# A change to a kernel

A Trainium2 kernel in raw Bass. Each change is traced through the code before it is run; then its result is given, and at the end why.

## The inputs

From the reference program:

~~~python
D_MODEL = 1024
BATCH = 1
SEQ = 512
DEPTH = 1
DEC_BATCH = 1
DEC_SEQ = 1024
PAST_LEN = 128
D_RWKV = 512
RWKV_HEAD = 64
RWKV_HEADS = D_RWKV // RWKV_HEAD
W_LORA = 32
A_LORA = 32
G_LORA = 96
GN_EPS = 64e-5
C_CONV = 512
CONV_W = 31
LN_EPS = 1e-5
N_BRANCHES = 2
N_EXPERTS = 16
D_FF_EXPERT = 1024
CAPACITY_FACTOR = 2
RMS_EPS = 1e-6
RWKV_COLS = 3 * D_RWKV + 2 * W_LORA + 2 * A_LORA + G_LORA
IN_COLS = RWKV_COLS + 2 * C_CONV + N_BRANCHES * D_MODEL
kernel_name = "hybrid_rwkv7_conformer_ec_moe_encoder"
_drawn_inputs = setup_inputs
def setup_inputs(seed: int = 0) -> dict:
    key = jax.random.key(seed)
    ks = jax.random.split(key, 32)
    L, D, E, F = DEPTH, D_MODEL, N_EXPERTS, D_FF_EXPERT
    f32 = jnp.float32
    nrm = lambda k, shape, s: jax.random.normal(k, shape, f32) * s
    return {
        "x_prompt": nrm(ks[0], (BATCH, SEQ, D), 1.0),
        "x_sample": nrm(ks[1], (DEC_BATCH, DEC_SEQ, D), 1.0),
        "norm_mix": 1.0 + nrm(ks[2], (L, D), 0.05),
        "w_in": nrm(ks[3], (L, D, IN_COLS), D ** -0.5),
        "shift_mu_prev": jax.random.uniform(ks[4], (L, RWKV_COLS), f32, 0.0, 0.5),
        "shift_mu_next": jax.random.uniform(ks[5], (L, RWKV_COLS), f32, 0.0, 0.5),
        "decay_w0": jax.random.uniform(ks[6], (L, 2, D_RWKV), f32, -5.0, -1.0),
        "decay_up": nrm(ks[7], (L, 2, W_LORA, D_RWKV), 0.1),
        "iclr_a0": nrm(ks[8], (L, 2, D_RWKV), 0.1),
        "iclr_up": nrm(ks[9], (L, 2, A_LORA, D_RWKV), 0.1),
        "gate_up": nrm(ks[10], (L, G_LORA, D_RWKV), G_LORA ** -0.5),
        "k_k": 0.85 + nrm(ks[11], (L, D_RWKV), 0.05),
        "k_a": 1.0 + nrm(ks[12], (L, D_RWKV), 0.05),
        "r_k": nrm(ks[13], (L, RWKV_HEADS, RWKV_HEAD), 0.1),
        "lnx_w": 1.0 + nrm(ks[14], (L, D_RWKV), 0.05),
        "lnx_b": nrm(ks[15], (L, D_RWKV), 0.02),
        "w_o_rwkv": nrm(ks[16], (L, D_RWKV, D), D_RWKV ** -0.5),
        "dw_kernel": nrm(ks[17], (L, CONV_W, C_CONV), CONV_W ** -0.5),
        "dw_bias": nrm(ks[18], (L, C_CONV), 0.02),
        "conv_ln_w": 1.0 + nrm(ks[19], (L, C_CONV), 0.05),
        "conv_ln_b": nrm(ks[20], (L, C_CONV), 0.02),
        "w_o_conv": nrm(ks[21], (L, C_CONV, D), C_CONV ** -0.5),
        "w_out": nrm(ks[22], (L, D, D), D ** -0.5),
        "norm_ffn": 1.0 + nrm(ks[23], (L, D), 0.05),
        "router_w": nrm(ks[24], (L, D, E), D ** -0.5),
        "router_b": nrm(ks[25], (L, E), 0.01),
        "exp_w_gate": nrm(ks[26], (L, E, D, F), D ** -0.5),
        "exp_w_up": nrm(ks[27], (L, E, D, F), D ** -0.5),
        "exp_w_down": nrm(ks[28], (L, E, F, D), F ** -0.5),
        "norm_final": 1.0 + nrm(ks[29], (D,), 0.05),
    }
def setup_inputs(seed=0):
    import zlib
    import numpy as np
    out = dict(_drawn_inputs(seed))
    spreads = {}
    factors = {'decay_up': 4.592,
     'iclr_a0': 3.725,
     'k_k': 3.644,
     'k_a': 2.898,
     'lnx_w': 3.434,
     'lnx_b': 7.835,
     'dw_bias': 4.051,
     'conv_ln_b': 5.72,
     'router_b': 25.484,
     'conv_ln_w': 3.485,
     'norm_ffn': 2.703}
    for name, (base, spread) in spreads.items():
        noise = np.random.default_rng([zlib.crc32(name.encode()), seed]).standard_normal(out[name].shape)
        drawn = base * np.exp(spread * noise) if base else spread * noise
        out[name] = __import__('jax').numpy.asarray(drawn.astype(out[name].dtype))
    for name, factor in factors.items():
        out[name] = (out[name] * factor).astype(out[name].dtype)
    return out
~~~

## The kernel

This version passes the check below. Parts that the changes do not touch are left out, as marked.

~~~python
import numpy as np
import concourse.bass as bass
from concourse import mybir
from contextlib import ExitStack
F32 = mybir.dt.float32
U32 = mybir.dt.uint32
F32R = mybir.dt.float32r
ALU = mybir.AluOpType
ACT = mybir.ActivationFunctionType
AXIS = mybir.AxisListType
P = 128
D = 1024
KD = D // P
T_PROMPT, T_SAMPLE = 512, 1024
T = T_PROMPT + T_SAMPLE
BLK = 512
NB = T // BLK
DR = 512
HEADS, HD = 8, 64
# ... lines 20 to 23 left out
CC = 512
CT = CC // P
TAPS = 31
PAD = TAPS // 2
E = 16
FF = 1024
CAP = [2 * T_PROMPT // E, 2 * T_SAMPLE // E]
# ... lines 31 to 35 left out
N_CONV, N_GATE, N_TILES = 2 * CT, 2 * KD, 38
# ... lines 37 to 41 left out
for _name, _n in (("norm_mix", KD), ("norm_ffn", KD), ("mu_prev", 14), ("mu_next", 14), ("k_k", HP), ("k_a", HP), ("r_k", HP),
                  ("decay_w0", 2 * HP), ("iclr_a0", 2 * HP), ("dw_bias", CT), ("conv_ln_w", CT), ("conv_ln_b", CT),
                  ("dw_kernel", CT * TAPS)):
# ... lines 45 to 61 left out
    def put(name, value, at=0):
# ... lines 63 to 71 left out
        after = t[:, None] > t[None, :] if d == 0 else t[:, None] < t[None, :]
# ... lines 73 to 113 left out
def allocate(nc, ctx, g):
# ... lines 115 to 119 left out
    def con(name, at=0, n=None, rows=slice(0, P)):
# ... lines 121 to 127 left out
    g.conv_dram = nc.dram_tensor("conv_dram", (P, CT, T), F32).ap()
# ... lines 129 to 148 left out
    for hp, at in enumerate(GROUP_AT):
# ... lines 150 to 156 left out
def small_units():
    units = {}
    for s in range(N_TILES):
# ... lines 160 to 162 left out
        if last is not None:
            for n in range(3):
                units[s, 4 + n] = ("turn", last, n)
            if last % 2 == 1:
                units[s, 7] = ("bonus", last // 2, 0)
# ... lines 168 to 172 left out
def taps_at(s):
    for i, at in enumerate(GROUP_AT):
        n = s - at - 5
        if 0 <= n:
            first = [0, 3, 7, 11, 15, 19, 23, 27, 31] if i < CT - 1 else [0, 3, 7, 11, 15, 20, 26, 31]
            if n + 1 < len(first):
                return [(i, tap) for tap in range(first[n], first[n + 1])]
# ... lines 180 to 195 left out
    at = i % 2 if d == 0 else 1 - i % 2
# ... lines 197 to 218 left out
    e.masks, at = place(WORK_KEY, [P, N_CON_ALL - N_CON])
# ... lines 220 to 222 left out
    e.decay, at = place(at, [HD, 2, NCH, HP, 2])
# ... lines 224 to 226 left out
    e.GB, at = several(at, [P, BASE, BASE], 2)
    e.XB, at = several(at, [P, BASE, 2, BASE], 2)
    (e.outer, e.outer_v), at = several(at, [P, BASE, BASE], 2)
# ... lines 230 to 234 left out
    at = WORK_CIN
# ... lines 236 to 239 left out
    at = WORK_CONV
# ... lines 241 to 243 left out
def scan_front(nc, a, g):
# ... lines 245 to 255 left out
    def mk(name, at=0, n=None):
# ... lines 257 to 290 left out
    def products(pe, d, j, first, second):
# ... lines 292 to 294 left out
        for hp in L4:
            for r in ROWS:
                if d == 0:
                    nc.tensor.matmul(bank[first][r, hp * P:(hp + 1) * P], KB[d][u][r, hp, 1, c],
                                     AR[d][u][r, hp, :, c], start=True, stop=True)
                else:
                    nc.tensor.matmul(bank[first][r, hp * P:hp * P + CH], KB[d][u][r, hp, 1, c],
# ... lines 302 to 328 left out
        for x, n, count, name, at in (((G_, 0, 2, "mask_a", 0), (M_, 1, 1, "mask_b", 0)) if d == 0 else
                                      ((RB_, 0, 1, "mask_a", 3 * HD), (M_, 1, 2, "mask_b", 2 * HD))):
# ... lines 331 to 335 left out
    def masked_c(dve, d, j, pair):
        dve.wait_ge(e.m_c[1], j + 1)
        lo = pair[0]
        src = banks[HD:P, lo:lo + 2, d * HP * CH:(d + 1) * HP * CH]
# ... lines 340 to 355 left out
        tt = nc.vector.tensor_tensor
# ... lines 357 to 370 left out
def project(nc, a, g, block, e):
    with ExitStack() as ctx:
# ... lines 373 to 417 left out
        m_rate, m_keys, m_values, m_bonus, m_turn = (
            sem(f"p_m_{n}") for n in ("rate", "keys", "values", "bonus", "turn"))
        a_rate, a_exp, a_square, a_norm, a_bonus, a_stage = (
            sem(f"p_a_{n}") for n in ("rate", "exp", "square", "norm", "bonus", "stage"))
# ... lines 422 to 427 left out
        span = lambda t, lo=0, hi=T: g.banks[:, 3 * (t % 2) * BLK + lo:3 * (t % 2) * BLK + hi]
# ... lines 429 to 450 left out
        def emptied(u):
# ... lines 452 to 454 left out
            if kind == "bonus":
# ... lines 456 to 549 left out
        def _(pe):
# ... lines 551 to 564 left out
            def first(t, b, k):
# ... lines 566 to 595 left out
            def bonus(q, out):
# ... lines 597 to 611 left out
            def values(hp, b, out):
                pe.wait_ge(shifted, 3 * hp + 4)
                for n in range(4):
                    lo = b * BLK + n * P
                    mm = nc.tensor.transpose(out[:, n * P:(n + 1) * P], val[:, lo:lo + P], g.c("ident"))
                mm.then_inc(m_values, 1)
            def unit(u):
# ... lines 619 to 624 left out
                elif kind == "bonus":
                    bonus(n, out)
# ... lines 627 to 635 left out
            for b in range(NB):
                for t in range(2):
                    if b == 0:
                        pe.wait_ge(w_split, t + 1)
                    for k in range(KD):
                        if t == 0:
                            split_in(b, k)
                        mm = first(t, b, k)
# ... lines 644 to 724 left out
        def _(act):
# ... lines 726 to 728 left out
            def high(t):
                act.wait_ge(w_in, 16 * (t + 1))
                if t >= 2:
                    act.wait_ge(projected, t - 1)
                nc.scalar.activation(w_high[t % 2][:], w[:], ACT.Copy).then_inc(w_high_done, 1)
# ... lines 734 to 742 left out
            def h_top(b, lo, hi):
                for n in range(lo, hi):
# ... lines 745 to 749 left out
            high(0)
# ... lines 751 to 754 left out
            high(1)
# ... lines 756 to 772 left out
            def merge_gate(t, n):
                act.wait_ge(projected, t + 1)
                act.wait_ge(gate_out, 16 * n)
                act.wait_ge(cin_done, min(n // 3 + 1, CT))
# ... lines 777 to 828 left out
            def bonus(q):
                hp, b = divmod(q, NB)
                act.wait_ge(m_bonus, q + 1)
                nc.scalar.activation(g.bonus[:, 4 * b:4 * b + 4, 2 * hp:2 * hp + 2],
                                     unit_bank(number["bonus", q, 0])[:, 0:8].rearrange("p (n h) -> p n h", h=2),
# ... lines 834 to 861 left out
            for s in range(1, N_TILES + 1):
# ... lines 863 to 869 left out
                if s + 1 < N_TILES:
                    high(s + 1)
# ... lines 872 to 884 left out
                if last is not None:
                    stage(("turn", last, 1))
                    stage(("turn", last, 2))
                    if last % 2 == 1:
                        bonus(last // 2)
# ... lines 890 to 895 left out
                if s == N_TILES - 1:
                    act.wait_ge(conv_out, 16 * CT)
# ... lines 898 to 901 left out
        def _(dve):
# ... lines 903 to 942 left out
            def convolve_in(t, i):
                dve.wait_ge(projected, t + 1)
                dve.wait_ge(gated_done, i + 1)
                for lo, hi, shift in ((0, T_PROMPT, PAD), (T_PROMPT, T, 2 * PAD)):
                    ins = tt(cin[:, lo + shift:hi + shift], span(t, lo, hi), gated[:, lo:hi], ALU.mult)
                ins.then_inc(cin_done, 1)
            def convolve(i, tap):
# ... lines 950 to 958 left out
                else:
                    dve.wait_ge(conv_out, 16 * i)
                    for lo, hi, shift in ((0, T_PROMPT, 0), (T_PROMPT, T, PAD)):
                        ins = stt(conv[:, lo:hi], cin[:, lo + shift + tap:hi + shift + tap], wt,
                                  acc[:, lo + shift:hi + shift], ALU.mult, ALU.add)
                    ins.then_inc(conv_done, 1)
                    dve.wait_ge(conv_done, i + 1)
            def shift(t, tile):
                out, n, at = dest(tile), tile - T_LORA, moved.index(tile)
                dve.wait_ge(own_done, at + 1)
                for lo, hi in GROUPS:
                    ch.count(stt(out[:, lo + 1:hi], span(t, lo, hi - 1), g.v("mu_prev", n), out[:, lo + 1:hi],
                                 ALU.mult, ALU.add))
                ch.wait()
                for lo, hi in GROUPS:
                    ins = stt(out[:, lo:hi - 1], span(t, lo + 1, hi), g.v("mu_next", n), out[:, lo:hi - 1],
# ... lines 975 to 1056 left out
            dve.wait_ge(conv_out, 16 * CT)
# ... lines 1058 to 1061 left out
MIX_ORDER = (1, 2, 0)
MIX_TILES = 2 * KD
QT = BLK // P
def scan(nc, a, g, block, e):
    with ExitStack() as ctx:
# ... lines 1067 to 1088 left out
        yb, vt, sq = in_fe(0, 0), in_fe(1, 0), in_fe(0, 1)
        small = sb("small", [P, 4, QT, HEADS])
        heads = lambda v: v.rearrange("p (h c) -> p h c", c=HD)
        each = lambda v: v.unsqueeze(2).to_broadcast([P, HEADS, HD])
        first_rows = lambda q: slice(MIX_ORDER[0] * BLK + q * P, MIX_ORDER[0] * BLK + (q + 1) * P)
        DONE_AT = MIX_ORDER[0] * BLK // CH + BLK // CH - 1
        c_in, c_added, c_sum, c_mean, c_rooted, c_normed = (
            sem(f"s_c_{n}") for n in ("in", "added", "sum", "mean", "rooted", "normed"))
        ln_in, f_centred, f_squared, f_summed, f_rooted, f_normed, f_extra, f_weighed, f_shifted = (
            sem(f"s_f_{n}") for n in ("ln_in", "centred", "squared", "summed", "rooted", "normed", "extra",
# ... lines 1099 to 1115 left out
        def landed(eng, sem4, d, i, each):
            eng.wait_ge(sem4[d][i % 2], each * (i // 2 + 1))
# ... lines 1118 to 1120 left out
        def _(sp):
# ... lines 1122 to 1180 left out
            def finished(i):
# ... lines 1182 to 1184 left out
                for q in range(QT):
                    if i == 0:
                        sp.wait_ge(c_normed, CT)
                        sp.dma_start(ya[q][:], g.y_dram[0, first_rows(q), :]).then_inc(ya_in, 16)
                    else:
# ... lines 1190 to 1194 left out
                        else:
                            sp.dma_start(vt[q], g.v_tok[first_rows(q), :]).then_inc(vt_in, 16)
            for i in range(NCH):
# ... lines 1198 to 1223 left out
                if i == 2:
                    sp.dma_start(cv[:], g.conv_dram[:, :, MIX_ORDER[0] * BLK:(MIX_ORDER[0] + 1) * BLK]).then_inc(c_in, 16)
# ... lines 1226 to 1460 left out
        def _(pool):
# ... lines 1462 to 1492 left out
            def shift(q):
                pool.wait_ge(f_extra, q + 1)
                tt(vt[q], vt[q], lnb[:], ALU.add).then_inc(f_shifted, 1)
# ... lines 1496 to 1525 left out
        def _(dve):
# ... lines 1527 to 1569 left out
            def conv(i):
# ... lines 1571 to 1575 left out
                if i == 6:
                    ch.wait()
                    for k in range(CT):
# ... lines 1579 to 1590 left out
                if i == 11:
                    dve.wait_ge(c_rooted, 2)
                    for k in range(CT):
# ... lines 1594 to 1602 left out
            def centre(q):
# ... lines 1604 to 1606 left out
                ch.link(nc.vector.tensor_reduce(small[:, 0, q, :], heads(ya[q][:]), AXIS.X, ALU.add))
                stt(heads(ya[q][:]), each(small[:, 0, q, :]), -1.0 / HD, heads(ya[q][:]), ALU.mult, ALU.add)\
                    .then_inc(f_centred, 1)
            def variance(q):
                dve.wait_ge(f_squared, q + 1)
                nc.vector.tensor_reduce(small[:, 1, q, :], heads(sq[q]), AXIS.X, ALU.add).then_inc(f_summed, 1)
            def extra(q):
                dve.wait_ge(vt_in, 16 * QT)
                tt(heads(vt[q]), heads(vt[q]), each(g.bonus[:, QT * MIX_ORDER[0] + q, :]), ALU.mult).then_inc(f_extra, 1)
            def normalise():
                dve.wait_ge(f_rooted, 1)
                ch.link(nc.vector.reciprocal(small[:, 3, :, :], small[:, 2, :, :]))
                for q in range(QT):
                    tt(heads(ya[q][:]), heads(ya[q][:]), each(small[:, 3, q, :]), ALU.mult).then_inc(f_normed, 1)
            def joined(q):
                dve.wait_ge(f_weighed, q + 1)
                dve.wait_ge(f_shifted, q + 1)
                tt(ya[q][:], ya[q][:], vt[q], ALU.add)
            def aside(i):
# ... lines 1626 to 1630 left out
                if i == 21:
                    for q in range(QT):
                        variance(q)
                    for q in range(QT):
                        extra(q)
# ... lines 1636 to 1688 left out
def mixing(nc, a, g):
    SLOTS = MIX_TILES * NB
    SEG = 2 * E
    with ExitStack() as ctx:
# ... lines 1693 to 1699 left out
        c_high, c_low = sb("x_c_high", [P, CT, BLK], F32R), sb("x_c_low", [P, CT, BLK], F32R)
# ... lines 1701 to 1705 left out
        sq = [sb(f"x_sq{i}", [P, BLK]) for i in range(CT)]
        ya, lnw, lnb = g.ya, g.lnw, g.lnb
        yb = [sb(f"x_yb{j}", [P, DR]) for j in range(2)]
        vt = [sb(f"x_vt{j}", [P, DR]) for j in range(QT)]
# ... lines 1710 to 1720 left out
        top, top_p = sb("x_top", [48, CAP[1]]), sb("x_top_p", [48, CAP[0]])
        place, place_p = sb("x_place", [48, CAP[1]], U32), sb("x_place_p", [48, CAP[0]], U32)
        first, first_p = sb("x_first", [48, CAP[1]]), sb("x_first_p", [48, 2 * CAP[0]])
        pick, pick_p = sb("x_pick", [48, CAP[1]]), sb("x_pick_p", [48, CAP[0]])
        diff, diff_p = sb("x_diff", [48, CAP[1]]), sb("x_diff_p", [48, CAP[0]])
        rest, rest_p = sb("x_rest", [48, CAP[1]]), sb("x_rest_p", [48, CAP[0]])
        w_in = [sem(f"x_w_in{j}") for j in range(2)]
        g_in, x0_in = [sem(f"x_g_in{j}") for j in range(3)], [sem(f"x_x0_in{j}") for j in range(3)]
        y_in, yb_in = [sem(f"x_y_in{j}") for j in range(QT)], [sem(f"x_yb_in{j}") for j in range(2)]
# ... lines 1730 to 1735 left out
        centred, squared, summed, rooted, normed, extra, done, gate, turned, y_high_done, y_split = (
            sem(f"x_{n}") for n in ("centred", "squared", "summed", "rooted", "normed", "extra", "done", "gate",
# ... lines 1738 to 1750 left out
        tok = lambda n: slice(MIX_ORDER[n] * BLK, (MIX_ORDER[n] + 1) * BLK)
        rows = lambda n, q: slice(MIX_ORDER[n] * BLK + q * P, MIX_ORDER[n] * BLK + (q + 1) * P)
        cols = lambda q: slice(q * P, (q + 1) * P)
        heads = lambda v: v[:].rearrange("p (h c) -> p h c", c=HD)
        each = lambda v: v.unsqueeze(2).to_broadcast([P, HEADS, HD])
# ... lines 1756 to 1764 left out
        later = lambda n, q: QT * (n - 1) + q
# ... lines 1766 to 1768 left out
        with nc.Block() as block:
            @block.sync
            def _(sp):
                def load_w(s):
                    if s >= 2:
                        sp.wait_ge(w_split, s - 1)
                    sp.dma_start(w[s % 2][:], a["w_mix"][s % MIX_TILES, :, :]).then_inc(w_in[s % 2], 16)
# ... lines 1776 to 1786 left out
                def load_y(n, q):
                    sp.wait_ge(turned, later(n, q) + 1)
                    sp.dma_start(ya[q][:], g.y_dram[0, rows(n, q), :]).then_inc(y_in[q], 16)
                    sp.dma_start(vt[q][:], g.v_tok[rows(n, q), :]).then_inc(y_in[q], 16)
                def load_yb(n, q):
                    t = later(n, q)
# ... lines 1793 to 1799 left out
                def load_cv(n):
                    sp.wait_ge(c_split, CT * n)
# ... lines 1802 to 1814 left out
                for s in range(SLOTS):
                    n, j = divmod(s, MIX_TILES)
# ... lines 1817 to 1844 left out
            def _(pool):
                tt = nc.gpsimd.tensor_tensor
                def low(s):
                    pool.wait_ge(w_high_done, s + 1)
                    tt(w_low[s % 2][:], w[s % 2][:], w_high[s % 2][:].bitcast(F32), ALU.subtract).then_inc(w_split, 1)
                def both(n, q):
                    t = later(n, q)
                    pool.wait_ge(y_in[q], 32 * n)
                    pool.wait_ge(yb_in[q % 2], 16 * (t // 2 + 1))
                    tt(ya[q][:], ya[q][:], yb[q % 2][:], ALU.add).then_inc(p_sum, 1)
                def weigh(n, q):
# ... lines 1856 to 1862 stand in the diff
                    tt(c_low[:, i, :], cv[:, i, :], c_high[:, i, :].bitcast(F32), ALU.subtract).then_inc(c_split, 1)
                def x_norm(n, q):
                    t = QT * n + q
                    pool.wait_ge(x_copied, t + 1)
                    pool.wait_ge(inverted, QT * n + 1)
                    pool.wait_ge(h_stored[q % 2], 16 * (t // 2))
                    tt(h[q % 2][:], x_at(n, q), rs[:, 2, q:q + 1].to_broadcast([P, D]), ALU.mult).then_inc(x_scaled, 1)
                    pool.wait_ge(x_scaled, q + 1)
# ... lines 1871 to 1879 left out
                for i in range(CT):
                    conv_low(0, i)
                low(0)
                low(1)
                for s in range(SLOTS):
                    n, j = divmod(s, MIX_TILES)
                    if s >= 1 and s + 1 < SLOTS:
                        low(s + 1)
# ... lines 1888 to 1893 stand in the diff
                        fold_square(j - KD - 1)
                pool.wait_ge(c_in, 48)
                for q in range(QT):
                    x_norm(NB - 1, q)
            @block.tensor
            def _(pe):
                def gate_up(n, q):
                    pe.wait_ge(sg_in, 16 * (n + 1))
# ... lines 1902 to 1920 left out
                def mean(n):
# ... lines 1922 to 1924 left out
                    for i in range(CT):
                        mm = nc.tensor.matmul(small_bank[:], g.c("ones"), cv[:, i, :], start=(i == 0),
                                              stop=(i == CT - 1))
                    mm.then_inc(c_mean, 1)
                def var(n):
                    pe.wait_ge(c_centred, CT * n)
                    for i in range(CT):
                        pe.wait_ge(c_squared, later(n, i) + 1)
                        mm = nc.tensor.matmul(small_bank[:], g.c("ones"), sq[i][:], start=(i == 0), stop=(i == CT - 1))
# ... lines 1934 to 1988 left out
                def turn_picks(n, best, where):
                    slots, r = CAP[n], slice(SEG * n, SEG * n + E)
                    pe.wait_ge(picked, 2 - n)
                    ident = g.c("ident", at=SEG * n, n=E, rows=r)
                    nc.tensor.transpose(score_bank[0:slots, 0:E], best[r, :], ident)
                    nc.tensor.transpose(score_bank[:, E:2 * E], where[r, :], ident).then_inc(picked_t, 1)
                def product(out, s, at, high, low, first, last, k):
                    c = slice(at * P, (at + 1) * P)
                    nc.tensor.matmul(out[:], w_high[s % 2][:, c], high[:, k, :], start=first, stop=False)
                    nc.tensor.matmul(out[:], w_high[s % 2][:, c], low[:, k, :], start=False, stop=False)
                    return nc.tensor.matmul(out[:], w_low[s % 2][:, c], high[:, k, :], start=False, stop=last)
                def branch_c(s, n, j):
# ... lines 2001 to 2005 left out
                    for i in range(CT):
                        if j == 0:
                            pe.wait_ge(c_split, CT * n + i + 1)
                        mm = product(ab_bank(j)[1], s, HP + i, c_high, c_low, i == 0, i == CT - 1, i)
# ... lines 2010 to 2016 left out
                def out(s, n, o):
                    pe.wait_ge(w_split, s + 1)
                    if o < 4:
                        pe.wait_ge(ab_read, KD * n + (7, 8)[o // 2])
                    else:
                        pe.wait_ge(x_done, KD * n + o - 3)
                    for k in range(KD):
                        if o == 0:
                            if k == KD - 1 and n + 1 < NB:
# ... lines 2026 to 2031 stand in the diff
                gate_up(0, 0)
                gate_up(0, 1)
                turn(0, 0)
                gate_up(0, 2)
                turn(0, 1)
                gate_up(0, 3)
                turn(0, 2)
# ... lines 2039 to 2041 left out
                for s in range(SLOTS):
                    n, j = divmod(s, MIX_TILES)
                    more, back = n + 1 < NB, n >= 1
                    if j < KD:
# ... lines 2046 to 2052 left out
                        if j == 1 and back:
                            turn_logits(n - 1)
                        if j == 2 and more:
                            mean(n + 1)
                        if j == 6 and back:
                            turn_aff(n - 1)
                        if j == 4 and more:
                            var(n + 1)
# ... lines 2061 to 2071 stand in the diff
                            if o in (3, 4):
                                gate_up(n + 1, o - 1)
                n = NB - 1
                sum_squares(False)
                logits(n, 1)
                sum_squares(True)
                turn_logits(n)
                for q in range(QT):
                    turn_x(n, q)
                turn_aff(n)
                turn_picks(0, top_p, first_p)
            @block.scalar
            def _(act):
                def high(s):
                    act.wait_ge(w_in[s % 2], 16 * (s // 2 + 1))
                    if s >= 2:
                        act.wait_ge(tiles, s - 1)
                    nc.scalar.activation(w_high[s % 2][:], w[s % 2][:], ACT.Copy).then_inc(w_high_done, 1)
                def mix_high(n, j):
                    i = KD * n + j
                    act.wait_ge(mixed, i + 1)
                    if n >= 1 and j == 0:
                        act.wait_ge(tiles, MIX_TILES * n)
                    nc.scalar.activation(m_high[:, j, :], ga[i % 3][:], ACT.Copy).then_inc(m_high_done, 1)
                def conv_squares(n):
                    for i in range(CT):
                        act.wait_ge(c_centred, later(n, i) + 1)
# ... lines 2099 to 2105 left out
                def conv_silu(n):
                    for i in range(CT):
                        act.wait_ge(c_normed, later(n, i) + 1)
                        nc.scalar.activation(cv[:, i, :], cv[:, i, :], ACT.Silu, bias=g.v("conv_ln_b", i),
                                             scale=g.v("conv_ln_w", i)).then_inc(c_silu, 1)
                def conv_high(n):
                    if n >= 1:
                        act.wait_ge(tiles, MIX_TILES * (n - 1) + KD)
                    for i in range(CT):
                        if n >= 1:
                            act.wait_ge(c_silu, later(n, i) + 1)
                        nc.scalar.activation(c_high[:, i, :], cv[:, i, :], ACT.Copy).then_inc(c_high_done, 1)
                def square(n, q):
                    act.wait_ge(centred, later(n, q) + 1)
                    act.wait_ge(c_var, n)
                    nc.scalar.activation(sq[q][:], ya[q][:], ACT.Square).then_inc(squared, 1)
                def root(n, q):
                    act.wait_ge(summed, later(n, q) + 1)
                    nc.scalar.activation(small[q][:, 2, :], small[q][:, 1, :], ACT.Sqrt, bias=g.c("eps", 1, 1),
                                         scale=1.0 / HD).then_inc(rooted, 1)
                def y_top(n, q):
                    act.wait_ge(turned, QT * n + q + 1)
                    if n >= 1 and q == 0:
                        act.wait_ge(tiles, MIX_TILES * (n - 1) + KD)
                    nc.scalar.activation(y_high[:, :, cols(q)], turn_bank.rearrange("p (h c) -> p h c", c=P), ACT.Copy)\
                      .then_inc(y_high_done, 1)
# ... lines 2132 to 2181 left out
                y_top(0, 0)
                high(0)
                y_top(0, 1)
                high(1)
                y_top(0, 2)
                y_top(0, 3)
                for s in range(SLOTS):
                    n, j = divmod(s, MIX_TILES)
                    more, back = n + 1 < NB, n >= 1
                    if s >= 1 and s + 1 < SLOTS and j != KD:
# ... lines 2192 to 2199 stand in the diff
                        if 1 <= j < 1 + QT:
                            x_square(n - 1, j - 1)
                            x_copy(n - 1, j - 1)
                            x_root(n - 1, j - 1)
                        if j == 5:
                            exponent(n - 1)
                    if more:
                        if j == 3:
# ... lines 2208 to 2223 stand in the diff
                        if KD + 1 <= j:
                            tile_square(j - KD - 1)
                n = NB - 1
                tile_square(KD - 1)
                logits_out(n)
                roots()
                exponent_table()
                end_copy(0)
# ... lines 2232 to 2236 left out
            def _(dve):
                ch = Chain(dve, dve_step)
                tt, ts, stt = nc.vector.tensor_tensor, nc.vector.tensor_scalar, nc.vector.scalar_tensor_tensor
                def mix(n, j):
# ... lines 2241 to 2245 left out
                    dve.wait_ge(tiles, MIX_TILES * n + j + 1)
# ... lines 2247 to 2254 left out
                def add_x(n, o):
                    i = KD * n + o
                    dve.wait_ge(tiles, MIX_TILES * n + KD + o + 1)
# ... lines 2258 to 2261 left out
                    tt(xt[:, o, :], out_bank(o)[:], x0[i % 3][:], ALU.add).then_inc(x_done, 1)
                def centre(n, q):
                    dve.wait_ge(p_sum, later(n, q) + 1)
                    ch.link(nc.vector.tensor_reduce(small[q][:, 0, :], heads(ya[q]), AXIS.X, ALU.add))
                    stt(heads(ya[q]), each(small[q][:, 0, :]), -1.0 / HD, heads(ya[q]), ALU.mult, ALU.add)\
                        .then_inc(centred, 1)
                def variance(n, q):
                    dve.wait_ge(squared, later(n, q) + 1)
# ... lines 2270 to 2280 stand in the diff
                        dve.wait_ge(p_shifted, later(n, q) + 1)
                        ch.link(tt(ya[q][:], ya[q][:], vt[q][:], ALU.add))
                    dve.wait_ge(gate, QT * n + q + 1)
                    tt(ya[q][:], gate_bank(q)[:], ya[q][:], ALU.mult).then_inc(done, 1)
                def y_rest(n, q):
                    dve.wait_ge(y_high_done, QT * n + q + 1)
                    tt(y_low[:, :, cols(q)], turn_bank.rearrange("p (h c) -> p h c", c=P),
                       y_high[:, :, cols(q)].bitcast(F32), ALU.subtract).then_inc(y_split, 1)
                def conv_centre(n):
                    dve.wait_ge(c_mean, n)
                    for i in range(CT):
                        stt(cv[:, i, :], small_bank[:], -1.0 / CC, cv[:, i, :], ALU.mult, ALU.add).then_inc(c_centred, 1)
# ... lines 2293 to 2300 stand in the diff
                    tt(c_low[:, i, :], cv[:, i, :], c_high[:, i, :].bitcast(F32), ALU.subtract).then_inc(c_split, 1)
                def inverts():
                    t = QT * (NB - 1) + 1
                    dve.wait_ge(x_summed, 1)
                    ch.link(nc.vector.tensor_copy(rs[:, 0, :], sum_bank[:, 0:QT]))
                    dve.wait_ge(x_summed, 2)
                    tt(rs[:, 0, :], last_bank[:, 0:QT], rs[:, 0, :], ALU.add).then_inc(x_squared, 1)
# ... lines 2308 to 2346 left out
                def join(best, where, first, pick, rest, diff, here, far, width):
                    back = slice(None, None, -1)
                    slots = where.shape[1]
                    twice = lambda v: v.unsqueeze(1).to_broadcast([E, first.shape[1] // slots, slots])
                    places = first[here, :].rearrange("p (x c) -> p x c", c=slots)
                    ch.link(nc.vector.tensor_copy(first[pairs, 0:slots], where[pairs, :]))
# ... lines 2353 to 2355 left out
                    ch.link(nc.vector.tensor_copy(rest[here, :], first[far, 0:slots]))
                    ch.link(stt(diff[here, :], rest[here, back], float(width), first[here, 0:slots], ALU.add, ALU.subtract))
# ... lines 2358 to 2360 left out
                def keep(n):
                    dve.wait_ge(picked_t, 2 - n)
                    r = slice(0, CAP[n])
# ... lines 2364 to 2371 left out
                for q in range(2, QT):
                    y_rest(0, q - 2)
                    finish(0, q)
                y_rest(0, 2)
                y_rest(0, 3)
# ... lines 2377 to 2384 left out
                for s in range(SLOTS):
                    n, j = divmod(s, MIX_TILES)
                    more, back = n + 1 < NB, n >= 1
# ... lines 2388 to 2399 left out
                        if j == 4:
                            soften(n - 1)
                        if j == 5:
                            weights(n - 1)
                        if j == 7:
                            fill(n - 1)
                    if more:
                        if j == 3:
# ... lines 2408 to 2416 stand in the diff
                            centre(n + 1, at)
                        if 1 <= at <= QT:
# ... lines 2419 to 2429 stand in the diff
                        for m in rounds:
                            pick_eight(score, top, place, pairs, m)
                        if j == MIX_TILES - 2:
                            join(top, place, first, pick, rest, diff, tail, lead, BLK)
                        if j == MIX_TILES - 1:
                            keep(1)
                n = NB - 1
                add_x(n, KD - 1)
                inverts()
                soften(n)
                weights(n)
                fill(n)
                dve.wait_ge(filled, NB)
                for m in range(CAP[0] // 8):
# ... lines 2444 to 2447 left out
def experts(nc, a, g):
    SLOTS = CAP[0] + CAP[1]
    UNITS, RING = 12, 6
    with ExitStack() as ctx:
# ... lines 2452 to 2461 left out
        fold = sb("e_fold", [CAP[0], D])
# ... lines 2463 to 2465 left out
        ye = [sb(f"e_y{n}", [CAP[n], D]) for n in range(2)]
        row = [sb(f"e_row{n}", [P, 1], U32) for n in range(2)]
        own_row = sb("e_own_row", [CAP[0], 1], U32)
        last_row = [own_row, row[1]]
        put = [sb(f"e_put{n}", [CAP[n], 1], U32) for n in range(2)]
        wt = [sb(f"e_wt{n}", [CAP[n], 1]) for n in range(2)]
# ... lines 2472 to 2491 left out
        with nc.Block() as block:
# ... lines 2493 to 2514 left out
            def _(pool):
# ... lines 2516 to 2528 left out
                def rows_out():
                    pool.wait_ge(turned, 4 * E)
                    pool.wait_ge(weights_ready, E)
                    for n in range(2):
                        pool.indirect_dma_start(xe[n][0:CAP[n], :], None, g.xacc,
# ... lines 2534 to 2546 left out
            def _(pe):
                def product(out, left, right, first, last):
                    nc.tensor.matmul(out, left[0], right[0], start=first, stop=False)
                    nc.tensor.matmul(out, left[0], right[1], start=False, stop=False)
                    return nc.tensor.matmul(out, left[1], right[0], start=False, stop=last)
                def turn(e, q):
# ... lines 2553 to 2556 left out
                    for half in range(2):
                        k, at = q + half * KD // 2, half * SLOTS
                        nc.tensor.transpose(g.bank[4 + q][:, at:at + CAP[1]], xe[1][:, k * P:(k + 1) * P],
                                            g.c("ident"))
                    both = g.bank[4 + q][:, 0:2 * SLOTS].rearrange("p (x c) -> p x c", x=2)[:, :, CAP[1]:SLOTS]
# ... lines 2562 to 2588 left out
                def down(e, f):
# ... lines 2590 to 2596 left out
                    for half in range(2):
                        product(g.bank[2 + half][:], (hid_parts[:, f, 0:CAP[1]], hid_parts[:, f, SLOTS + CAP[0]:2 * SLOTS]),
                                (w_high[u][:, at[half]], w_low[u][:, at[half]]), f == 0, f == FT - 1)
                    both = hid_parts[:, f, CAP[1]:SLOTS + CAP[0]]
# ... lines 2601 to 2621 left out
            def _(act):
# ... lines 2623 to 2639 left out
                def fold_low(e):
                    act.wait_ge(down_done, e * FT + FT)
                    act.wait_ge(joined, e * 2)
                    for half in range(2):
                        ins = nc.scalar.activation(fold[:, half * BLK:(half + 1) * BLK],
                                                   g.bank[half][CAP[0]:2 * CAP[0], :], ACT.Copy)
# ... lines 2646 to 2651 left out
                def root(lo, hi):
                    act.wait_ge(squared, hi)
                    nc.scalar.activation(stats[:, lo:hi, 1], stats[:, lo:hi, 0], ACT.Sqrt, bias=g.c("eps", 0, 1),
                                         scale=1.0 / D).then_inc(rooted, 1)
                def row_root(n):
                    act.wait_ge(merged, 4 - 2 * n)
                    act.wait_ge(squared, NT)
                    r, t = slice(0, CAP[n]), NT + n
# ... lines 2660 to 2663 left out
                def expert(e, more=True):
                    for f in range(FT):
# ... lines 2666 to 2677 left out
                        if f >= 1 and (more or f + 5 < UNITS):
                            weights_high(*upcoming(e, f + 5))
                        if not more and f in (5, 6):
                            square(f - 5)
                    if not more:
# ... lines 2683 to 2685 left out
                    if not more:
                        for lo in (3, 6, 9):
                            for t in range(lo, lo + 3):
                                square(t)
                            root(lo, lo + 3)
                    if more:
# ... lines 2692 to 2699 left out
                    if not more:
# ... lines 2701 to 2710 left out
            def _(dve):
# ... lines 2712 to 2720 left out
                def hidden_low(e, f):
                    dve.wait_ge(hid_high_done, e * FT + (f + 1))
                    for lo, hi, to in ((0, CAP[1], SLOTS + CAP[0]), (CAP[1], SLOTS, SLOTS)):
                        ins = tt(hid_parts[:, f, to:to + hi - lo], hid[f % 2][:, lo:hi],
                                 hid_parts[:, f, lo:hi].bitcast(F32), ALU.subtract)
# ... lines 2726 to 2732 left out
                def scale(e):
                    dve.wait_ge(added, e * 32)
                    for n in range(2):
                        nc.vector.tensor_copy(put[n][:], g.index[0:CAP[n], n, bass.ds(e, 1)])
                        ins = nc.vector.tensor_copy(wt[n][:], g.gate[0:CAP[n], n, bass.ds(e, 1)])
# ... lines 2738 to 2744 left out
                    for half in range(2):
                        c = slice(half * BLK, (half + 1) * BLK)
                        tt(ye[0][:, c], g.bank[half][0:CAP[0], :], fold[:, c], ALU.add).then_inc(joined, 1)
# ... lines 2748 to 2758 left out
                def merge(n):
                    dve.wait_ge(gathered, 32)
                    for half in range(2):
                        c = slice(half * BLK, (half + 1) * BLK)
                        src = g.bank[2 + half][:] if n else ye[0][:, c]
                        nc.vector.scalar_tensor_tensor(ye[n][:, c], src, wt[n][:], xe[n][0:CAP[n], c], ALU.mult, ALU.add)\
                            .then_inc(merged, 1)
                def row_normalise(n):
                    r, t = slice(0, CAP[n]), NT + n
# ... lines 2768 to 2772 left out
                def finish(e):
                    dve.wait_ge(added, e * 32)
                    nc.vector.tensor_copy(own_row[:], g.index[0:CAP[0], 0, bass.ds(e, 1)])
                    for n in range(2):
                        ins = nc.vector.tensor_copy(wt[n][:], g.gate[0:CAP[n], n, bass.ds(e, 1)])
# ... lines 2778 to 2785 left out
                    for half in range(2):
                        c = slice(half * BLK, (half + 1) * BLK)
                        tt(ye[0][:, c], g.bank[half][0:CAP[0], :], fold[:, c], ALU.add).then_inc(joined, 1)
# ... lines 2789 to 2794 left out
                def expert(e, more=True):
                    if more:
# ... lines 2797 to 2812 left out
                    if more:
# ... lines 2814 to 2821 left out
                    if more:
# ... lines 2823 to 2833 left out
def encoder(nc, a):
# ... lines 2835 to 2838 left out
    with ExitStack() as ctx:
        allocate(nc, ctx, g)
        with ExitStack() as mix:
            keep = lambda name, shape: mix.enter_context(nc.sbuf_tensor(name, shape, F32))
            g.ends = keep("ends", [P, 2, HP, NCH])
            g.bonus = keep("bonus", [P, T // P, HEADS])
            def share_tiles():
                g.gate = ctx.enter_context(nc.sbuf_tensor("gate", [P, 2, E], F32, side="right"))
                g.index = ctx.enter_context(nc.sbuf_tensor("index", [P, 2, E], U32, side="right"))
                g.pair = ctx.enter_context(nc.sbuf_tensor("pair", [P, E], U32, side="right"))
                share = lambda name, shape: mix.enter_context(nc.sbuf_tensor(name, shape, F32, side="right"))
                g.cv, g.lnw, g.lnb = share("cv", [P, CT, BLK]), share("lnw", [P, DR]), share("lnb", [P, DR])
# ... lines 2851 to 2867 left out
def laid_out(inputs):
# ... lines 2869 to 2874 left out
    for j in range(CT):
# ... lines 2876 to 2884 left out
    vec = np.concatenate([
# ... lines 2886 to 2888 left out
        col(f("dw_bias")[0], CT), col(f("conv_ln_w")[0], CT), col(f("conv_ln_b")[0], CT),
        f("dw_kernel")[0].reshape(TAPS, CT, P).transpose(2, 1, 0).reshape(P, CT * TAPS)], 1)
# ... lines 2891 to 2922 left out
~~~

## The check

Each version is built for the chip and then run in the instruction-level simulator with its race detector on. The run must end, and the outputs must be finite and agree with the reference within bounds. A version can fail by a data race, a semaphore race, a deadlock, NaN or inf, wrong values, a read of memory that it has not written, or a refusal by the build. The simulator fills memory that was never written with NaN and refuses most reads of bytes that still belong to an earlier tile.

## Change 1, to the kernel above

~~~diff
--- before.py
+++ after.py
@@ -1856,7 +1856,8 @@
                     t = later(n, q)
                     pool.wait_ge(normed, t + 1)
                     tt(ya[q][:], ya[q][:], lnw[:], ALU.mult).then_inc(p_weighed, 1)
-                    pool.wait_ge(extra, t + 1)
+                def shift_extra(n, q):
+                    pool.wait_ge(extra, later(n, q) + 1)
                     tt(vt[q][:], vt[q][:], lnb[:], ALU.add).then_inc(p_shifted, 1)
                 def conv_low(n, i):
                     pool.wait_ge(c_high_done, CT * n + i + 1)
@@ -1888,6 +1889,8 @@
                     if n + 1 < NB:
                         if 3 <= j < 3 + QT:
                             both(n + 1, j - 3)
+                        if 5 <= j < 5 + QT:
+                            shift_extra(n + 1, j - 5)
                         if KD + 1 <= j < KD + 1 + QT:
                             weigh(n + 1, j - KD - 1)
                     elif KD + 2 <= j:
@@ -2026,6 +2029,8 @@
                                 for q in range(2):
                                     gate_up(n + 1, q)
                             pe.wait_ge(m_split, KD * n + k + 1)
+                        if o == KD - 1 and k == KD // 2 and n == NB - 1:
+                            turn_picks(1, top, first)
                         mm = product(out_bank(o), s, k, m_high, m_low, k == 0, k == KD - 1, k)
                     mm.then_inc(tiles, 1)
                 pe.wait_ge(g.s_const, 32)
@@ -2061,11 +2066,9 @@
                     else:
                         o = j - KD
                         out(s, n, o)
-                        if o == 4:
+                        if o == (4 if more else 6):
                             pe.wait_ge(rw_done, 2)
                             logits(n, 0)
-                        if not more and o == KD - 2:
-                            turn_picks(1, top, first)
                         if more:
                             if 3 <= o < 3 + QT:
                                 turn(n + 1, o - 3)
@@ -2192,8 +2195,8 @@
                         high(s + 1)
                     if 1 <= j <= KD:
                         mix_high(n, j - 1)
-                    if j == KD:
-                        high(s + 1)
+                    if j == KD - 1:
+                        high(s + 2)
                     if back:
                         if j == 1:
                             logits_out(n - 1)
@@ -2208,16 +2211,16 @@
                             conv_squares(n + 1)
                         if j == 5:
                             conv_root(n + 1)
+                        if 12 <= j < 12 + QT:
+                            y_top(n + 1, j - 12)
                         if KD + 1 <= j < KD + 1 + QT:
                             root(n + 1, j - KD - 1)
                         if KD <= j < KD + QT:
                             square(n + 1, j - KD)
-                        if j == 7:
+                        if j == KD:
                             conv_silu(n + 1)
                         if j == KD + 1:
                             conv_high(n + 1)
-                        if 12 <= j < 12 + QT:
-                            y_top(n + 1, j - 12)
                     else:
                         if j == KD:
                             roots_table()
@@ -2270,11 +2273,13 @@
                     nc.vector.tensor_reduce(small[q][:, 1, :], heads(sq[q]), AXIS.X, ALU.add).then_inc(summed, 1)
                 def normalise(n, q):
                     t = later(n, q)
-                    at = QT * MIX_ORDER[n] + q
-                    tt(heads(vt[q]), heads(vt[q]), each(g.bonus[:, at, :]), ALU.mult).then_inc(extra, 1)
                     dve.wait_ge(rooted, t + 1)
                     ch.link(nc.vector.reciprocal(small[q][:, 3, :], small[q][:, 2, :]))
                     tt(heads(ya[q]), heads(ya[q]), each(small[q][:, 3, :]), ALU.mult).then_inc(normed, 1)
+                def add_bonus(n, q):
+                    at = QT * MIX_ORDER[n] + q
+                    dve.wait_ge(y_in[q], 32 * n)
+                    tt(heads(vt[q]), heads(vt[q]), each(g.bonus[:, at, :]), ALU.mult).then_inc(extra, 1)
                 def finish(n, q):
                     if n >= 1:
                         dve.wait_ge(p_weighed, later(n, q) + 1)
@@ -2293,8 +2298,8 @@
                 def conv_invert(n):
                     dve.wait_ge(c_rooted, n)
                     ch.link(nc.vector.reciprocal(cinv[:], cinv[:]))
-                def conv_normalise(n):
-                    for i in range(CT):
+                def conv_normalise(n, lo, hi):
+                    for i in range(lo, hi):
                         tt(cv[:, i, :], cv[:, i, :], cinv[:], ALU.mult).then_inc(c_normed, 1)
                 def conv_low(n, i):
                     dve.wait_ge(c_high_done, CT * n + i + 1)
@@ -2408,9 +2413,13 @@
                             conv_centre(n + 1)
                         if j == 5:
                             conv_invert(n + 1)
-                        if j == 6:
-                            conv_normalise(n + 1)
+                        if j in (6, 7):
+                            conv_normalise(n + 1, 2 * (j - 6), 2 * (j - 6) + 2)
+                        if 4 <= j < 4 + QT:
+                            add_bonus(n + 1, j - 4)
                         at = j - KD
+                        if 4 <= at < 4 + QT:
+                            y_rest(n + 1, at - 4)
                         if 1 <= at <= QT:
                             variance(n + 1, at - 1)
                         if 0 <= at < QT:
@@ -2419,11 +2428,9 @@
                             normalise(n + 1, at - 1)
                         if 2 <= at < 2 + QT:
                             finish(n + 1, at - 2)
-                        if at in (1, 2):
+                        if at in (6, 7):
                             for i in range(2):
-                                conv_low(n + 1, 2 * (at - 1) + i)
-                        if 4 <= at < 4 + QT:
-                            y_rest(n + 1, at - 4)
+                                conv_low(n + 1, 2 * (at - 6) + i)
                     elif j >= KD:
                         rounds = range(3 * (j - KD), min(3 * (j - KD) + 3, CAP[1] // 8))
                         dve.wait_ge(filled, n)
~~~

### Trace

**1. The diff, hunk by hunk.**
- Pool: `weigh` loses the `lnb` add, which becomes `shift_extra`, run at j=5..8. Touches `vt`, `extra`, `p_shifted`.
- PE: `turn_picks(1, top, first)` moves into `out` at o=7, k=4, n=2. Touches `score_bank`, `picked`, `picked_t`.
- PE: `logits(n, 0)` of the last block moves from o=4 to o=6.
- Act: `high(s + 1)` at j=8 becomes `high(s + 2)` at j=7. Touches `w_high`, `w_high_done`.
- Act: `y_top` goes ahead of `root` and `square`; `conv_silu` moves from j=7 to j=8.
- DVE: the bonus product leaves `normalise` and becomes `add_bonus` at j=4..7, with its own `y_in` wait.
- DVE: `conv_normalise` is split over j=6,7; `y_rest` goes ahead of `variance`; `conv_low` moves from j=9,10 to j=14,15.

**2. Is `vt` loaded before the early bonus product?** `normalise` formerly inherited the load through `p_sum`. `add_bonus` now has `dve.wait_ge(y_in[q], 32 * n)`. For the first call (n=1, q=0) this is 32, the sum of the `ya` and `vt` loads, 16 each. For n=2 it is 64. Could a later pair fill the count early? `load_y(2, q)` waits `turned` ≥ 4+q+1. That follows turn(1,q), `done`, `finish(1, q)` and so this DVE wait. The full count therefore means both loads landed, as the Trainium skill's DMA page requires when transfers share a semaphore.

**3. Is `vt` ordered across engines?** DVE writes with `.then_inc(extra, 1)`. Pool's `shift_extra` waits `later(n, q) + 1`: 1..4 in block 0, 5..8 in block 1, and `add_bonus` issues q in the same order. `finish` still waits `p_weighed` and `p_shifted` before reading. The next `vt` load waits for `turned`, after that read. Every access pair has a semaphore edge.

**4. Can Pool and DVE block each other here?** Pool j=5 runs `low(s+1)`, `both(1,2)`, `shift_extra(1,0)`. The last needs DVE's `add_bonus(1,0)` from j=4, which needs only a load. Pool j=8 needs DVE j=7, whose printed predecessors are `fill` (after PE's j=6 `turn_aff`) and `conv_normalise` (after `conv_invert`, Act's j=5 root, PE's j=4 `var`). Pool has already issued `low` for the slot after its own. No printed edge returns to a later Pool slot. The SP placement of `load_y` is left out; `both(n,q)` already needs it at Pool's j=3+q, one slot before DVE does.

**5. Does `high(s + 2)` duplicate or skip a tile?** s=7: `high(8)`, `mix_high(0,6)`, `high(9)`; s=8: none, because of `j != KD`; s=9: `high(10)`. The last such case is s=39: `high(40)`, `high(41)`. Each tile is split once and in order. `high(9)` waits `tiles` ≥ 8, so tile 7, the earlier user of `w_high[1]`, has finished; its matmuls waited for `w_split`, so Pool's read ended too. Does `tiles` ≥ 8 need `mix_high(0,7)`, now behind it? Tile 7 is a branch tile; on PE, `m_split` is awaited only in `out`. Its load needs `w_split` ≥ 8, which is tile 7's low part. The printed waits make no circle.

**6. The convolution chain.** DVE normalises parts 0,1 at j=6 and 2,3 at j=7, each incrementing `c_normed`. Act's `conv_silu` at j=8 waits `later(n, i) + 1` per part, and `conv_high` at j=9 still waits `c_silu` and `tiles`. `conv_low` at at=6,7 calls indices 0,1 then 2,3, all four. The next block's PE waits `c_split` ≥ `CT * n + i + 1` at j=0, after DVE's j=15.

**7. Does later `conv_low` stall SP?** `load_cv(n)` waits `c_split` ≥ `CT * n`. Its call sites are left out. Its n=2 load is first consumed by `mean(2)` at block 1, j=2, after DVE's j=15 of block 0. A call placed before that slot's weight loads would stall; no printed line shows one. This remains a residual risk, not a finding.

**8. `y_rest` ahead of `variance`: a DVE/Act circle?** At j=12 DVE runs `y_rest(n+1,0)`, then `variance(3)`. Act at j=12 runs `y_top(0)`, then `root(3)`. `y_top(0)` waits `turned`, from PE's turn(n+1,0) at o=3 (slot 11), which needs `finish(0)` from DVE j=10. `y_rest(0)` then passes, `variance(3)` increments `summed`, `root(3)` runs and `normalise(3)` follows. With `y_top` behind `root` this would have been circular; the diff moved it ahead. At j=13, `y_rest(1)` needs turn(1) at PE slot 12, which needs `finish(1)` (j=11) and `y_rest(0)` (j=12). At j=15, `y_rest(3)` needs turn(3) at slot 14, which needs `finish(3)` from j=13. Each points backwards.

**9. The gate banks in that same chain.** `finish(2)` at j=12 needs gate_up(2), issued in slot 11 after turn(0); `finish(3)` at j=13 needs gate_up(3) in slot 12 after turn(1). turn(1) waits on `y_rest(0)`, which precedes `finish(2)` on DVE. Block 1 repeats with the counts raised by 4.

**10. `turn_picks` inside an accumulation.** Could the transposes clear out(7)'s partial sums? The Trainium skill's PSUM page confines clearing to the bank written, so this needs `score_bank` to share out(7)'s bank. Before the change, `keep(1)` read `score_bank` with nothing printed holding out(7) back, so a shared bank would already have been a collision in the passing kernel. `first` still resolves to mixing's tile; `product`'s parameter is local to it. `logits(2,0)` still precedes the picks, so their relative order is unchanged.

**11. Does `picked` arrive?** `turn_picks` waits `picked` ≥ 1, from the picking and join at DVE j=14. Sixteen rounds (CAP[1]/8) end at j=13: range(15,16). Nothing printed there needs out(7)'s `tiles` increment; `add_x(2,7)` is after the loop. `keep(1)` at j=15 needs `picked_t`, which PE gives at k=4 of out(7), and out(7)'s own entry wait is `x_done` ≥ 20, met by add_x(2,3).

**12. Weighing.** No printed line gives a race, a circle or wrong arithmetic. The riskiest new access is the early in-place bonus product on `vt`, closed by `dve.wait_ge(y_in[q], 32 * n)` before it and `extra` after it. The riskiest ordering is `y_rest` before `variance`, closed by the matching move of `y_top`. What remains is SP's unseen `load_cv` placement. The forecast is that the version will pass.

Verdict before the run: it passes the check (chance of passing: 83 in 100).

### Result

The version passed the check. It also gave the right result on a Trainium2 chip.

## Why change 1 passed

A near version deadlocked:

~~~text
DeadlockException: Deadlock detected!
simulate(): machine quiescent with 26 timeline(s) still parked — deadlock:
  core 0 I-15849: parked on SemWait { wait: SyncWait { sync_type: semaphore, id: 132, ant_name: Some("x_x_done"), wait_mode: sem_ge_imm, wait_value: Some(5), wait_reg: None }, receive_overhead_ns: 0 }
  core 0 I-16132: parked on SemWait { wait: SyncWait { sync_type: semaphore, id: 140, ant_name: Some("x_normed"), wait_mode: sem_ge_imm, wait_value: Some(4), wait_reg: None }, receive_overhead_ns: 35 }
[cut]
~~~

From that version to this one:

~~~diff
--- before.py
+++ after.py
@@ -2030,4 +2030,6 @@
                                     gate_up(n + 1, q)
                             pe.wait_ge(m_split, KD * n + k + 1)
+                        if o == KD - 1 and k == KD // 2 and n == NB - 1:
+                            turn_picks(1, top, first)
                         mm = product(out_bank(o), s, k, m_high, m_low, k == 0, k == KD - 1, k)
                     mm.then_inc(tiles, 1)
@@ -2065,9 +2067,7 @@
                         o = j - KD
                         out(s, n, o)
-                        if o == 5:
+                        if o == (4 if more else 6):
                             pe.wait_ge(rw_done, 2)
                             logits(n, 0)
-                        if not more and o == KD - 2:
-                            turn_picks(1, top, first)
                         if more:
                             if 3 <= o < 3 + QT:
@@ -2212,4 +2212,6 @@
                         if j == 5:
                             conv_root(n + 1)
+                        if 12 <= j < 12 + QT:
+                            y_top(n + 1, j - 12)
                         if KD + 1 <= j < KD + 1 + QT:
                             root(n + 1, j - KD - 1)
@@ -2220,6 +2222,4 @@
                         if j == KD + 1:
                             conv_high(n + 1)
-                        if 12 <= j < 12 + QT:
-                            y_top(n + 1, j - 12)
                     else:
                         if j == KD:
@@ -2433,9 +2433,9 @@
                                 conv_low(n + 1, 2 * (at - 6) + i)
                     elif j >= KD:
-                        rounds = range(2 * (j - KD), 2 * (j - KD) + 2) if j < KD + CAP[1] // 16 else ()
+                        rounds = range(3 * (j - KD), min(3 * (j - KD) + 3, CAP[1] // 8))
                         dve.wait_ge(filled, n)
                         for m in rounds:
                             pick_eight(score, top, place, pairs, m)
-                        if j == MIX_TILES - 3:
+                        if j == MIX_TILES - 2:
                             join(top, place, first, pick, rest, diff, tail, lead, BLK)
                         if j == MIX_TILES - 1:
~~~

Step 8's ordering is where it could most easily have broken. In block 0, slot 12, the DVE issues `y_rest(n + 1, at - 4)` for q=0 before `variance(n + 1, at - 1)` for q=3. `y_rest` waits for `y_high_done`, which `y_top(1, 0)` raises; `root(1, 3)` waits for `summed` ≥ 4, which `variance(1, 3)` raises. Act must therefore issue `y_top(n + 1, j - 12)` before `root(n + 1, j - KD - 1)`, as this version does. `y_top(1, 0)` itself needs `turned`, from `turn(1, 0)` in PE slot 11, after `finish(1, 0)` in DVE slot 10, and `tiles` ≥ 8, which the eight branch tiles of PE slots 0 to 7 give.

The near version has the same DVE order, but its `y_top` stands after `conv_high`, behind `root`. Then `root(1, 3)` waits for `variance(1, 3)`, that sits behind `y_rest(1, 0)`, that waits for `y_top(1, 0)`, and that sits behind `root(1, 3)`. The message fits: `x_normed` ≥ 4 is the wait of Pool's `weigh(1, 3)` for `normalise(1, 3)`, which follows the blocked `root`. `x_x_done` ≥ 5 fits a DVE stopped before `add_x(0, 4)`; its waiter is not printed, likely an x0 load. The Trainium skill's PSUM page gives the rule: the ScalarE and VectorE queues are strict FIFO, so a wait holds the instructions behind it. The circle itself is not named by the message.

The trace in hindsight. The forecast was right. Step 8 decided it: it derived the exact circle that the near version ran into, and named the `y_top` move that opens it. Recounted and correct: `c_split`, `tiles` ≥ 8, `x_done` ≥ 20, and sixteen rounds ending in `range(15,16)`. Step 7 rested on the left-out call sites of `load_cv`, step 10 on the left-out bank choice for `score_bank` and `out_bank`, and steps 8 and 9 partly on the left-out body of `turn`. The result settles those doubts: no deadlock from `load_cv`, and no lost partial sum in `out(7)`; the right result on the chip agrees.

To carry over. When a wait on one in-order engine is moved ahead of work that another engine waits for, write both engines' issue order in that slot, and check that the instruction answering the moved wait does not stand behind one that needs the delayed work.
